# A change to a kernel

A Trainium2 kernel in raw Bass. Each change is traced through the code before it is run; then its result is given, and at the end why.

## The inputs

From the reference program:

~~~python
D_MODEL = 1024
BATCH = 1
SEQ = 256
DEPTH = 2
DEC_BATCH = 8
DEC_SEQ = 8
PAST_LEN = 2048
PAGE_SIZE = 128
N_EVEN = (DEPTH + 1) // 2
N_ODD = DEPTH // 2
N_MLA_HEADS = 8
Q_LORA = 256
KV_LORA = 256
D_NOPE = 64
D_ROPE = 32
D_V = 64
ROPE_BASE = 10000.0
MLA_SCALE = (D_NOPE + D_ROPE) ** -0.5
SWA_GROUPS = ((128, 1), (512, 4), (2048, 16))
N_SWA_GROUPS = 3
SWA_HEADS_PER_GROUP = 4
N_SWA_HEADS = N_SWA_GROUPS * SWA_HEADS_PER_GROUP
SWA_HEAD_DIM = 128
SWA_SCALE = SWA_HEAD_DIM ** -0.5
N_BUCKETS = 32
MAX_DISTANCE = 2048
IN_ATTN = Q_LORA + KV_LORA + D_ROPE + 3 * N_SWA_HEADS * SWA_HEAD_DIM
OUT_ATTN = N_MLA_HEADS * D_V + SWA_HEADS_PER_GROUP * SWA_HEAD_DIM
D_CONV = D_MODEL
CONV_WIDTH = 3
N_MEM = 256
N_MEM_HEADS = 4
MEM_HEAD_DIM = D_MODEL // N_MEM_HEADS
MEM_SCALE = MEM_HEAD_DIM ** -0.5
N_KEYS = 128
N_EXPERTS = N_KEYS * N_KEYS
N_PEER_HEADS = 8
D_KEY = 256
D_KEY_HALF = D_KEY // 2
TOPK = 16
PEER_BLOCK = 128
Q_BLOCK = 128
LN_EPS = 1e-5
~~~

The reference program's inputs, by name, type and shape:

~~~text
x_prompt: float32 [1, 256, 1024]
x_sample: float32 [8, 8, 1024]
cache_mla: float32 [1, 160, 128, 288]
page_table: int32 [8, 16]
cache_swa_w128: float32 [1, 8, 128, 2, 4, 128]
cache_swa_w512: float32 [1, 8, 512, 2, 4, 128]
cache_swa_w2048: float32 [1, 8, 2048, 2, 4, 128]
state_conv: float32 [1, 8, 2, 1024]
cache_mem_kv: float32 [2, 8, 256, 2, 4, 256]
mem_prompt: float32 [1, 256, 1024]
attn_w_in: float32 [1, 1024, 5152]
mla_q_norm: float32 [1, 256]
mla_kv_norm: float32 [1, 256]
mla_w_uq: float32 [1, 256, 768]
mla_w_uk: float32 [1, 256, 8, 64]
mla_w_uv: float32 [1, 256, 8, 64]
attn_w_out: float32 [1, 1024, 1024]
rel_bias: float32 [32, 12]
conv_w_in: float32 [1, 1024, 3072]
conv_w: float32 [1, 3, 1024]
conv_w_out: float32 [1, 1024, 1024]
mem_wq: float32 [2, 1024, 1024]
mem_wk: float32 [2, 1024, 1024]
mem_wv: float32 [2, 1024, 1024]
mem_wo: float32 [2, 1024, 1024]
ln_mix_g: float32 [2, 1024]
ln_mix_b: float32 [2, 1024]
ln_mem_g: float32 [2, 1024]
ln_mem_b: float32 [2, 1024]
ln_ffn_g: float32 [2, 1024]
ln_ffn_b: float32 [2, 1024]
peer_wq: float32 [2, 1024, 2048]
peer_subkeys: float32 [2, 8, 2, 128, 128]
peer_u: float32 [2, 16384, 1024]
peer_v: float32 [2, 16384, 1024]
~~~

## The kernel

This version passes the check below. Parts that the changes do not touch are left out, as marked.

~~~python
import math
import numpy as np
import concourse.bass as bass
from concourse import mybir
from contextlib import ExitStack, contextmanager
F32 = mybir.dt.float32
I32 = mybir.dt.int32
U32 = mybir.dt.uint32
ALU = mybir.AluOpType
ACT = mybir.ActivationFunctionType
AX = mybir.AxisListType.X
ds = bass.ds
STAGES = []
P = 128
D = 1024
KC = D // P
SEQ = 256
DEC_B, DEC_S = 8, 8
T = SEQ + DEC_B * DEC_S
TILES = [(0, 128), (128, 128), (256, 64)]
PROMPT_TILES = TILES[:2]
DEPTH = 2
# ... lines 23 to 25 left out
Q_LORA = KV_LORA = 256
NOPE, ROPE, D_V = 64, 32, 64
MLA_H = 8
MLA_SCALE = (NOPE + ROPE) ** -0.5
MLA_ROW = KV_LORA + ROPE
PAGE_ROW = KV_LORA + MLA_ROW
PAGE_PARTS = 12
# ... lines 33 to 35 left out
SWA_GROUPS = ((128, 1), (512, 4), (2048, 16))
# ... lines 37 to 40 left out
N_MEM, MEM_H, MEM_D = 256, 4, 256
# ... lines 42 to 60 left out
def wait(eng, sem, n):
    if not isinstance(n, int) or n > 0:
        eng.wait_ge(sem, n)
class Chain:
    def __init__(self, eng, sem, start=0):
        self.eng, self.sem, self.n, self.start = eng, sem, 0, start
# ... lines 67 to 70 left out
class Kernel:
    def __init__(self, nc, ctx, io):
        self.nc, self.ctx, self.io = nc, ctx, io
        self.copied = ctx.enter_context(nc.semaphore("swa_copied"))
        self.by_dist_stored = ctx.enter_context(nc.semaphore("by_dist_stored"))
        self.bias_spread = ctx.enter_context(nc.semaphore("bias_spread"))
        self.bias_tabled = ctx.enter_context(nc.semaphore("bias_tabled"))
        self.window_stored = ctx.enter_context(nc.semaphore("window_stored"))
        self.mem_keys_landed = [ctx.enter_context(nc.semaphore(f"mem_keys_landed{n}")) for n in range(4)]
        self.mem_values_landed = [ctx.enter_context(nc.semaphore(f"mem_values_landed{n}")) for n in range(4)]
        self.first_landed = ctx.enter_context(nc.semaphore("first_landed"))
        self.query_landed = ctx.enter_context(nc.semaphore("query_landed"))
        self.table_landed = ctx.enter_context(nc.semaphore("table_landed"))
        self.queries_zeroed, self.n_zeroed = ctx.enter_context(nc.semaphore("queries_zeroed")), 0
        self.final_landed, self.final_var, self.final_root, self.final_normed, self.final_stored = [
            ctx.enter_context(nc.semaphore(f"final_{n}")) for n in ("landed", "var", "root", "normed", "stored")]
        self.wq_landed = [ctx.enter_context(nc.semaphore(f"wq_landed{n}")) for n in range(4)]
        self.pages_early = ctx.enter_context(nc.semaphore("pages_early"))
        self.pages_later = ctx.enter_context(nc.semaphore("pages_later"))
        self.bias_landed = ctx.enter_context(nc.semaphore("bias_landed"))
# ... lines 91 to 96 stand in the diff
        self.held, self.bank, self.blocks, self.bank_size = [], 0, 0, 36
        names = [f"rows_landed{g}" for g in range(GATHERING)]
        self.gathered = {n: ctx.enter_context(nc.semaphore(n)) for n in names}
        self.first_sem = max(s.num for s in self.gathered.values()) + 1
        self.ps = ctx.enter_context(nc.psum_tensor("ps", [P, 8, 512], F32))
# ... lines 102 to 104 left out
        self.xT = self.sb(ctx, "xT", [P, KC, T])
        self.first_weights = self.h[:, :, :].rearrange("p i d -> p (i d)")[:, 0:KC * 272].rearrange("p (c n) -> p c n", c=KC)
    def sb(self, ctx, name, shape, dt=F32, side="left"):
        return ctx.enter_context(self.nc.sbuf_tensor(name, shape, dt, side=side))
    def plan_copies(self):
        io, pieces, zero_rows = self.io, [], []
# ... lines 111 to 123 left out
    def copy_some(self, eng, n):
        for _ in range(min(n, len(self.copies) - self.n_copied)):
            dst, src = self.copies[self.n_copied]
            eng.dma_start(dst, src).then_inc(self.copied, 16)
            self.n_copied += 1
    def store_zero_rows(self, eng):
        for dst, src in self.zero_rows:
            eng.dma_start(dst, src).then_inc(self.copied, 16)
    def sem(self, name):
        num = self.first_sem + self.bank * self.bank_size + len(self.held)
        assert len(self.held) < self.bank_size
        self.held.append(self.nc.alloc_semaphore(name=name, num=num))
        return self.held[-1]
    @contextmanager
    def block(self):
        STAGES.append(self.held[0].name if self.held else "-")
        if self.blocks >= 2:
            first = self.first_sem + (self.bank + 1) % 3 * self.bank_size
            self.nc.sync.sem_clear(range(first, first + self.bank_size))
# ... lines 143 to 146 left out
        self.held, self.bank, self.blocks = [], (self.bank + 1) % 3, self.blocks + 1
def start_stage(k):
    nc, io = k.nc, k.io
    with ExitStack() as ctx:
# ... lines 151 to 154 left out
        jobs = []
# ... lines 156 to 180 left out
        def _(act):
            for n, (_, rows, dst, t0, half) in enumerate(jobs):
                act.wait_ge(turned, n + 1)
                bank = k.ps[:, n % 2, :].rearrange("p (j t) -> p j t", j=4)
                act.activation(dst[:, half * 4:half * 4 + 4, t0:t0 + rows], bank[:, :, 0:rows],
                               ACT.Copy).then_inc(bank_free, 1)
def gemm_stage(k, name, jobs, beside=None, copies=(), slots=2, ahead=None, room=None, first_slot=0, behind=None):
    nc = k.nc
    with ExitStack() as ctx:
        ring = k.sb(ctx, name + "_w", [P, slots, KC * 512]) if room is None else room
        landed = [k.sem(f"{name}_w_landed{s}") for s in range(slots)]
# ... lines 192 to 229 left out
        def _(pe):
            for kind, aT, w, chunk, out, pairs, base in plan():
                kc = aT.shape[1]
                def product(i):
# ... lines 234 to 306 left out
    def __init__(self, k, ctx, name, slots, tile=None, first_slot=0):
        self.k, self.slots, self.ahead, self.first_slot = k, slots, 0, first_slot
        self.tile = k.sb(ctx, name + "_w", [P, slots, KC * 512]) if tile is None else tile
# ... lines 310 to 313 left out
        src = w[:, (2 * i + n % 2) * chunk:(2 * i + n % 2 + 1) * chunk].rearrange("(c p) n -> p c n", p=P)
# ... lines 315 to 317 left out
    def load_ahead(self, sp, job, free=None):
        self.k.n_ahead += 16
        self.next_ahead = self.k.n_ahead
        kept, self.first_slot = self.first_slot, self.first_slot if free is None else self.next_slot
# ... lines 322 to 330 left out
def joined_stage(k, name, ring, out_job, norm, mid=(), last=(), turn_at=0, memT=None, copies=(), zeros_behind=None, head=None, beside=None, next_job=None, rest=None, beside_loads=None):
    nc = k.nc
    gain_src, shift_src = norm
    units = [(job, i) for job in ([out_job] if out_job else []) + list(mid) + list(last)
             for i in range(job[2].shape[1] // job[3] // 2)]
# ... lines 336 to 338 left out
    with ExitStack() as ctx:
# ... lines 340 to 343 left out
        NR = ring.slots
        w_landed = [k.sem(f"{name}_w_landed{s}") for s in range(NR)]
        chunk_done, bank_free = k.sem(name + "_chunk_done"), k.sem(name + "_bank_free")
        landed, mem_landed = k.sem(name + "_landed"), k.sem(name + "_mem_landed")
# ... lines 348 to 360 left out
        first = 1 if head is not None else 2 if ring.ahead else 0
# ... lines 362 to 562 left out
    def __init__(self, k, job, banks, landed, due, regions):
        self.k, self.regions, self.banks, self.landed, self.due = k, regions, banks, landed, due
        _, self.aT, self.w, self.chunk, _ = job
        self.pieces = {}
        for s, region, c0, n in regions:
            for i in range(n):
                self.pieces[s, c0 + i] = region[:, i * self.chunk:(i + 1) * self.chunk]
# ... lines 570 to 574 left out
    def place(self, name):
        if self.landed[1] is None:
            self.landed[1] = self.k.sem(name + "_second_landed")
        self.tile_done, self.tile_taken = self.k.sem(name + "_tile_done"), self.k.sem(name + "_tile_taken")
# ... lines 579 to 593 left out
    def take(self, dve, s, i):
        dve.wait_ge(self.tile_done, 2 * s + i + 1)
        x = self.k.x[:, i, s * self.chunk:(s + 1) * self.chunk]
        dve.scalar_tensor_tensor(out=x, in0=x, scalar=ALPHA, in1=self.k.ps[:, self.banks[i], :],
                                 op0=ALU.mult, op1=ALU.add).then_inc(self.tile_taken, 1)
# ... lines 599 to 601 left out
        t0, rows = TILES[2]
# ... lines 603 to 608 left out
        rows = TILES[2][1]
# ... lines 610 to 615 left out
    def __init__(self, k, layer, front, ring, out_job, norm):
        self.k, self.ring, self.norm, self.done = k, ring, norm, len(TILES) * layer
        _, self.aT, _, self.chunk, _ = out_job
        rows = front[:, 4 * D:6 * D]
        self.gain, self.shift = rows[:, 0:D], rows[:, D:2 * D]
    def place(self, ctx, name):
        k = self.k
        self.stats = k.sb(ctx, name + "_norm_stats", [P, 3, 2, 6])
        self.mv = k.sb(ctx, name + "_norm_mean_var", [P, 3, 2])
        self.rstd = k.sb(ctx, name + "_norm_rstd", [P, 3])
        self.tile_done = k.sem(name + "_tile_done")
        self.turned, self.taken = k.sem(name + "_norm_turned"), k.sem(name + "_taken")
    def load(self, sp):
        for dst, src in zip((self.gain, self.shift), self.norm):
            sp.dma_start(dst, bass.AP(src.tensor, src.offset, [[0, P], [1, D]])).then_inc(self.k.final_landed, 16)
    def product(self, pe, i):
        k, (t0, rows) = self.k, TILES[i]
        for s in range(2):
            if i == 0:
                pe.wait_ge(k.w_ahead[s], self.ring.ahead)
            for c in range(KC):
                mm = pe.matmul(k.ps[:, 4 * s + i, :], self.aT[:, c, t0:t0 + rows], self.ring.view(s, KC, self.chunk)[:, c, :],
                               start=c == 0, stop=c == KC - 1)
        mm.then_inc(self.tile_done, 1)
    def product_of_halves(self, pe, i):
        k, (t0, rows) = self.k, TILES[i]
# ... lines 642 to 647 left out
        k, rows = self.k, TILES[i][1]
        pe.wait_ge(k.final_normed, self.done + i + 1)
        for half in range(2):
# ... lines 651 to 658 left out
        k, rows = self.k, TILES[i][1]
# ... lines 660 to 662 left out
        k, (t0, rows) = self.k, TILES[i]
        for half in range(2):
# ... lines 665 to 669 left out
        k, rows = self.k, TILES[2][1]
# ... lines 671 to 675 left out
        k, rows = self.k, TILES[i][1]
# ... lines 677 to 687 left out
        for half in range(2):
# ... lines 689 to 701 left out
    def __init__(self, k, front, g, b, y):
        self.k, self.y, self.sources, self.done = k, y, (g, b), len(TILES) * DEPTH
        rows = front[:, 4 * D:]
        self.gain, self.shift = rows[:, 0:D], rows[:, D:2 * D]
        self.stats = rows[:, 2 * D:2 * D + 36].rearrange("p (i h n) -> p i h n", i=3, h=2)
        self.mv = rows[:, 2 * D + 36:2 * D + 42].rearrange("p (i n) -> p i n", i=3)
        self.rstd = rows[:, 2 * D + 42:2 * D + 45]
    def load(self, sp):
        for n, src in enumerate(self.sources):
            sp.dma_start((self.gain, self.shift)[n], bass.AP(src.tensor, src.offset, [[0, P], [1, D]])).then_inc(self.k.final_landed, 16)
    def vector(self, dve, link, i):
        k, rows = self.k, TILES[i][1]
        x, stats, mv, rstd = k.x[0:rows, i, :], self.stats[0:rows, i], self.mv[0:rows, i], self.rstd[0:rows, i:i + 1]
        link(dve.scalar_tensor_tensor(out=x, in0=x, scalar=ALPHA, in1=k.h[0:rows, i, :], op0=ALU.mult, op1=ALU.add))
        for half in range(2):
# ... lines 717 to 727 left out
        k, rows = self.k, TILES[i][1]
        act.wait_ge(k.final_var, self.done + i + 1)
        act.activation(self.rstd[0:rows, i:i + 1], self.rstd[0:rows, i:i + 1], ACT.Sqrt).then_inc(k.final_root, 1)
    def store(self, sp, i):
        k, rows = self.k, TILES[i][1]
        sp.wait_ge(k.final_normed, self.done + i + 1)
        sp.dma_start(self.y[i], k.x[0:rows, i, :]).then_inc(k.final_stored, 16)
# ... lines 735 to 753 left out
def attend_prompt(k, name, units, cols, scale, mask_scales, beside=None, room=None):
# ... lines 755 to 767 left out
        o_ready, o_taken = k.sem(name + "_o_ready"), k.sem(name + "_o_taken")
        block = ctx.enter_context(k.block())
        U = len(units)
# ... lines 771 to 825 left out
                dve.scalar_tensor_tensor(out=dst, in0=src, scalar=mask_scales, in1=units[u]["bias"],
                                         op0=ALU.mult, op1=ALU.add).then_inc(s_read, 1) \
# ... lines 828 to 839 left out
            def take(u):
                dve.wait_ge(o_ready, u + 1)
                for b, dst in enumerate(units[u]["outs"]):
                    last = dve.tensor_copy(dst, k.ps[:, 6 + u % 2, b * P:(b + 1) * P])
                last.then_inc(o_taken, 1)
# ... lines 845 to 872 left out
    def __init__(self, k, qT):
        self.k, self.qT, self.heads = k, qT, qT.shape[1]
        flat = k.h[:, :, :].rearrange("p i d -> p (i d)")[:, 0:DEC_B * self.heads * PAD]
        self.tile = flat.rearrange("p (u a q) -> p u a q", u=DEC_B, a=self.heads)
# ... lines 877 to 889 left out
        GROUPS = DEC_B // GB
# ... lines 891 to 900 left out
        o_taken, o_turned, out_done = k.sem(name + "_o_taken"), k.sem(name + "_o_turned"), k.sem(name + "_out_done")
        early = a.get("early")
# ... lines 903 to 912 left out
            def load_keys(u):
                for j in range(NPART):
                    m = u * NPART + j
                    if m < a["keys_ahead"]:
                        continue
                    wait(sp, k_used, m - KS + 1)
                    a["load_keys"](sp, u, j, m % KS).then_inc(k_landed[m % KS], 16)
# ... lines 920 to 1074 left out
    def __init__(self, k, ctx, e):
        self.k, self.e = k, e
        self.wq = k.sb(ctx, "qs_wq", [P, 2, MLA_H * (NOPE + 2 * ROPE)])
        self.wuk = k.sb(ctx, "qs_wuk", [P, 2, MLA_H * NOPE])
        self.csT = k.sb(ctx, "qs_csT", [P, 2, T])
        self.gq, self.gkv = k.sb(ctx, "lt_gq", [P, Q_LORA]), k.sb(ctx, "lt_gkv", [P, KV_LORA])
        self.cs = k.sb(ctx, "lt_cs", [P, 3, 2, 16])
    def load(self, sp):
        k, io = self.k, self.k.io
        for dst, src in ((self.gq, io["mla_q_norm"]), (self.gkv, io["mla_kv_norm"])):
# ... lines 1085 to 1094 left out
    nc, io = k.nc, k.io
# ... lines 1096 to 1107 left out
        rows = e["rows"]
# ... lines 1109 to 1174 left out
    io = k.io
# ... lines 1176 to 1192 left out
def query_stage(k, e, weights, pages, bias):
    nc, io = k.nc, k.io
    with ExitStack() as ctx:
# ... lines 1196 to 1272 left out
        def _(dve):
            dve.wait_ge(k.query_landed, weights.due)
            for g in range(2):
                dve.wait_ge(rope_made, g + 1)
                wait(dve, rope_taken, g)
                for v in range(2):
                    last = dve.tensor_tensor(out=rot[:, v, :], in0=k.ps[:, 4 + 2 * g + v, 0:T], in1=csT[:, v, :], op=ALU.mult)
# ... lines 1280 to 1294 left out
def mla_values_stage(k, e):
    nc, io = k.nc, k.io
    with ExitStack() as ctx:
        wuv = e["wuv"]
        made = k.sem("mv_made")
# ... lines 1300 to 1315 left out
class BiasByDistance:
    def __init__(self, k, ctx):
        self.k = k
        self.rows = 3 * (N_BUCKETS + 1)
        self.hot = k.sb(ctx, "bs_hot", [self.rows, N_DIST])
        self.byd = k.sb(ctx, "bs_by_dist", [3 * SWA_H, N_DIST])
        self.rel = k.sb(ctx, "bs_rel", [self.rows, 3 * SWA_H])
        self.chunks = [(c, min(512, N_DIST - c)) for c in range(0, N_DIST, 512)]
    def place(self):
        self.made = self.k.sem("bs_made")
    def load(self, sp):
        k, io = self.k, self.k.io
# ... lines 1328 to 1334 left out
    def vector(self, dve):
        for n, (c0, w) in enumerate(self.chunks):
            dve.wait_ge(self.made, n + 1)
            dve.tensor_copy(self.byd[:, c0:c0 + w], self.k.ps[0:3 * SWA_H, 2 + n, 0:w])
    def store(self, pool):
        k = self.k
        pool.dma_start(k.io["bias_by_dist"].rearrange("g h n -> (g h) n"), self.byd[:, :]).then_inc(k.by_dist_stored, 16)
    def spread(self, pool):
        k, io = self.k, self.k.io
# ... lines 1344 to 1347 left out
class BiasTables:
    first = 16 * (4 * DEC_S + 24)
    count = first + 16 * SWA_H * (PACK - 1)
    def __init__(self, k, Bp, Bs):
        self.k, self.Bp, self.Bs = k, Bp, Bs
        self.zeroed = k.sem("bs_zeroed")
    def gpsimd(self, pool):
# ... lines 1355 to 1377 left out
        pool.wait_ge(k.bias_tabled, BiasTables.first)
# ... lines 1379 to 1382 left out
class Stores:
    def __init__(self, begin, sem, due, ahead=None, queries=None):
        self.begin, self.sem, self.due, self.ahead, self.queries = begin, sem, due, ahead, queries
# ... lines 1386 to 1391 left out
    def gpsimd(self, pool):
        if self.queries:
            self.queries(pool)
    def tensor(self, pe, u):
# ... lines 1396 to 1402 stand in the diff
        block = ctx.enter_context(k.block())
        if stores:
            @block.sync
            def _(sp):
# ... lines 1407 to 1412 stand in the diff
                    mm = pe.transpose(k.ps[0:src.shape[1], n % 4, j * P:j * P + rows], src, k.ident[0:rows, 0:rows])
                mm.then_inc(turned, 1)
        @block.scalar
        def _(act):
            for n, (srcs, rows, dst) in enumerate(jobs):
                act.wait_ge(turned, n + 1)
                src = k.ps[0:srcs[0].shape[1], n % 4, :].rearrange("p (j t) -> p j t", j=4)[:, 0:len(srcs), 0:rows]
                act.activation(dst, src, ACT.Copy).then_inc(taken, 1)
def even_mixer(k, oT, out_job, next_job, rooms):
    nc, io = k.nc, k.io
    w_in = io["attn_w_in"][0]
    first = Q_LORA + KV_LORA + ROPE
    with ExitStack() as ctx:
        e = {"oT": oT}
        with ExitStack() as c1:
            rows = e["rows"] = k.sb(c1, "e_rows", [P, 3, MLA_ROW])
# ... lines 1429 to 1438 left out
            pages = LatentPages(k, c1, e)
            with ExitStack() as cb:
                bias = BiasByDistance(k, cb)
                with ExitStack() as c2:
# ... lines 1443 to 1445 left out
                    def behind(sp):
                        bias.load(sp)
                        weights.load(sp)
                        pages.load_table(sp)
                        k.copy_some(sp, DEC_B)
                    gemm_stage(k, "lat", [("tok", k.xT, w_in[:, 0:first], 272, e["latent"])], behind=behind,
                               room=e["ring"][:, 0:2 * KC * 512].rearrange("p (a n) -> p a n", a=2),
# ... lines 1453 to 1460 stand in the diff
            kT = k.sb(c1, "e_kT", [P, 12, T])
            e["bias_s"] = k.sb(c1, "e_bias_s", [P, SWA_KEYS])
            arena = k.sb(c1, "e_arena", [P, 15360])
            room = swa_room(arena, e["ring"])
            with ExitStack() as c2:
                kv = arena[:, 0:9216].rearrange("p (i n) -> p i n", i=3)
# ... lines 1467 to 1475 left out
                early = EarlyProjection(k, out_job, (4, 6), [k.first_landed, None], (64, 32), [
# ... lines 1477 to 1486 left out
                queries = PackedQueries(k, swa_qT)
                units = []
                for qb in range(2):
                    n = (qb + 1) * P
                    for h in range(SWA_H):
                        scores, keys = [], []
                        for g in range(3):
                            q = swa_qT[:, 4 * g + h, qb * P:(qb + 1) * P]
                            for kb in range(qb + 1):
# ... lines 1496 to 1498 left out
                                keys.append((c0, [kv[:, kb, v0:v0 + P]]))
                        units.append({"scores": scores, "keys": keys, "bias": Bp[:, h, qb, :, 0:n],
                                      "outs": [e["oT"][:, 4 + h, qb * P:(qb + 1) * P]]})
                attend_prompt(k, "swp", units, 3 * SEQ, 1.0, SWA_SCALE, Stores(
                    lambda sp: store_windows(k, kv, sp), k.window_stored, 0,
                    None, queries.gpsimd), e["ring"][:, 0:4608])
# ... lines 1505 to 1511 stand in the diff
        s, p = (hf[:, 1024 * i:1024 * (i + 1)].rearrange("p (a e n) -> p a e n", a=2, e=2) for i in range(2))
        pT = hf[:, 2048:3072].rearrange("p (a j n) -> p a j n", a=2, j=4)
        stat = k.sb(ctx, "mlp_stat", [P, 2, 4, 2])
        scored, s_read, max_ready = k.sem("mlp_scored"), k.sem("mlp_s_read"), k.sem("mlp_max")
# ... lines 1516 to 1521 stand in the diff
        def keys(u):
            return (units[u][0] + 1) * P
        def queries(u):
            return slice(units[u][0] * P, (units[u][0] + 1) * P)
        def score_banks(u):
# ... lines 1527 to 1533 stand in the diff
        @block.tensor
        def _(pe):
            def scores(u):
                pair, n, qs = units[u][1], keys(u), queries(u)
# ... lines 1538 to 1554 left out
                        j = half * nk + kb
                        mm = pe.transpose(k.ps[:, 4 + u % 2, j * P:(j + 1) * P], p[:, u % 2, half, kb * P:(kb + 1) * P], k.ident[:, :])
                mm.then_inc(turned, 1)
            def values(u):
                pair, nk = units[u][1], keys(u) // P
                pe.wait_ge(pT_ready, u + 1)
                wait(pe, o_taken, u - 1)
                for kb in range(nk):
                    for half in range(2):
                        h = 2 * pair + half
                        mm = pe.matmul(k.ps[64 * half:64 * half + 64, 6 + u % 2, 0:P],
                                       e["vp"][:, kb, D_V * h:D_V * (h + 1)], pT[:, u % 2, half * nk + kb, :],
                                       start=kb == 0, stop=kb == nk - 1)
                mm.then_inc(o_ready, 1)
            scores(0)
# ... lines 1570 to 1579 stand in the diff
            link = Chain(dve, chain)
            def maxima(u):
                n = keys(u)
# ... lines 1583 to 1605 left out
        def _(act):
            def exps(u):
# ... lines 1608 to 1610 left out
                for half in range(2):
                    last = act.activation(p[:, u % 2, half, 0:n], s[:, u % 2, half, 0:n], ACT.Exp,
                                          bias=stat[:, u % 2, 1, half:half + 1], scale=MLA_SCALE,
                                          accum_out=stat[:, u % 2, 2, half:half + 1])
                last.then_inc(exp_done, 1)
            def take(u):
                act.wait_ge(o_ready, u + 1)
                act.activation(e["oT"][:, units[u][1], queries(u)], k.ps[:, 6 + u % 2, 0:P], ACT.Copy).then_inc(o_taken, 1)
            exps(0)
            for u in range(U):
                n = 2 * keys(u)
                act.wait_ge(turned, u + 1)
                wait(act, o_ready, u - 1)
                act.activation(pT[:, u % 2].rearrange("p j n -> p (j n)")[:, 0:n], k.ps[:, 4 + u % 2, 0:n], ACT.Copy).then_inc(pT_ready, 1)
                if u + 1 < U:
# ... lines 1626 to 1631 stand in the diff
        self.k, self.e = k, e
        ring, part = e["ring"], 4 * PAGE_ROW
        starts = [0, part, 4 * KC * 512 - 2 * part, 4 * KC * 512 - part, 2 * part, 3 * part, 4 * part]
        self.parts = [ring[:, c:c + part].rearrange("p (j n) -> p j n", j=4) for c in starts]
        self.q = ring[:, 5 * part:5 * part + 2 * DEC_B * MLA_H * DEC_S].rearrange("p (c u h s) -> p c u h s", c=2, u=DEC_B, h=MLA_H)
        self.mask = k.sb(ctx, "ms_mask", [P, DEC_S])
        self.table = ring[:, 11904:11904 + DEC_B * N_PAGES].bitcast(I32)
    def load_table(self, sp):
        io, landed = self.k.io, self.k.table_landed
        sp.dma_start(self.table[:, :], bass.AP(io["page_table"].tensor, 0, [[0, P], [1, DEC_B * N_PAGES]])).then_inc(landed, 16)
        sp.dma_start(self.mask[0:64, :], io["causal_new"]).then_inc(landed, 16)
    def load_early(self, sp):
        sp.wait_ge(self.k.table_landed, 32)
        for n in PARTS_EARLY:
            self.load_part(sp, self.parts[n], self.k.pages_early, self.numbers(sp, n))
# ... lines 1647 to 1652 stand in the diff
        sp.dma_start(self.e["ring"][:, 3 * KC * 512:].rearrange("p (c n) -> p c n", c=KC),
                     self.k.io["attn_w_in"][0][:, first + 3 * GW:first + 3 * GW + 512].rearrange("(c p) n -> p c n", p=P)
                     ).then_inc(self.k.first_landed, 16)
# ... lines 1656 to 1659 left out
    def load_part(self, sp, pages, landed, page_numbers):
        for j, page in enumerate(page_numbers):
            sp.dma_start(pages[:, j, :],
                         self.k.io["mla_pages"][ds(page, 1)].rearrange("a p c -> (a p) c")).then_inc(landed, 16)
def mla_sample(k, e, latent):
    nc, io = k.nc, k.io
    with ExitStack() as ctx:
# ... lines 1667 to 1672 left out
        half = PAST // 2
# ... lines 1674 to 1677 left out
        landed = [k.sem(f"mls_landed{i}") for i in range(PAGE_PARTS)]
# ... lines 1679 to 1682 left out
        o_taken, o_turned, out_done = k.sem("mls_o_taken"), k.sem("mls_o_turned"), k.sem("mls_out_done")
        block = ctx.enter_context(k.block())
        C, PG = 3, 3
# ... lines 1686 to 1691 left out
        def _(sp):
# ... lines 1693 to 1696 left out
            for n in range(FIRST_PART, 4 * DEC_B):
                wait(sp, v_used, n - PAGE_PARTS + 1)
                latent.load_part(sp, slot(n), landed[n % PAGE_PARTS], latent.numbered.pop(n))
                if n + len(PARTS_NUMBERED_AHEAD) < 4 * DEC_B:
                    latent.numbered[n + len(PARTS_NUMBERED_AHEAD)] = latent.numbers(sp, n + len(PARTS_NUMBERED_AHEAD))
                if n % 4 == 3:
# ... lines 1703 to 1708 stand in the diff
        @block.tensor
        def _(pe):
            def wait_part(n):
# ... lines 1712 to 1715 left out
                else:
                    pe.wait_ge(landed[n % PAGE_PARTS], 64 * ((n - FIRST_PART) // PAGE_PARTS + 1))
            def q(u, t):
                return latent.q[:, t, u].rearrange("p h s -> p (h s)")
            def score(u):
                for c in range(2):
                    idx = C * u + c
                    pages = [slot(4 * u + 2 * r + c) for r in range(2)]
# ... lines 1724 to 1730 left out
                    for part in range(4):
                        for r in range(2):
                            bank = k.ps[64 * r:64 * r + 64, idx % 4, :].rearrange("p (a b) -> p a b", a=4)
# ... lines 1734 to 1755 left out
            def values(u):
                pe.wait_ge(pT_ready, PG * u + 2)
                wait(pe, o_taken, u)
# ... lines 1759 to 1786 left out
        def _(act):
# ... lines 1788 to 1792 left out
            for u in range(DEC_B):
                wait(act, v_used, 4 * u)
                for g in range(PG):
                    act.wait_ge(p_turned, PG * u + g + 1)
                    bank = k.ps[:, 4 + (PG * u + g) % 2, :]
# ... lines 1798 to 1867 left out
def swa_sample(k, e, queries, kT, room, ahead, early):
    io = k.io
# ... lines 1870 to 1890 left out
    def values(slot, kk, h):
# ... lines 1892 to 1913 left out
class Memory:
    def __init__(self, k, layer, front):
        io = k.io
        self.layer = layer
        sizes = [4 * D, KC * N_MEM, 8 * T, 8 * T]
        kv, mem, oT, qT = [front[:, sum(sizes[:i]):sum(sizes[:i + 1])] for i in range(4)]
        self.weights = kv.rearrange("p (c n) -> p c n", c=KC)
        self.kv = kv.rearrange("p (i n) -> p i n", i=2)
        self.T = mem.rearrange("p (c n) -> p c n", c=KC)
        self.oT, self.qT = [x.rearrange("p (a t) -> p a t", a=8) for x in (oT, qT)]
        self.queries = ("feat", k.xT, io["mem_wq"][layer], 512, self.qT[:, :, :].rearrange("p a t -> p (a t)"))
# ... lines 1925 to 1930 stand in the diff
        self.k, self.layer = k, layer
        self.S = ctx.enter_context(k.nc.sbuf_tensor(f"p{layer}e_S", [P, N_KEYS, T - P], F32, side="right"))
        self.flat = self.S[:, :, :].rearrange("p a t -> p (a t)")
        n = KC * 512
        self.wq = [self.flat[:, i * n:(i + 1) * n].rearrange("p (c n) -> p c n", c=KC) for i in range(4)]
        self.memory_keys = self.flat[:, 0:2 * n].rearrange("p (u a m) -> p u a m", u=4, a=2 * MEM_H)
        self.memory_values = self.flat[:, 2 * n:4 * n].rearrange("p (u i d) -> p u i d", u=4, i=2)
        self.ring = self.flat[:, 4 * n:6 * n].rearrange("p (a n) -> p a n", a=2)
    def load(self, sp, n):
        src = self.k.io["peer_wq"][self.layer][:, n * 512:(n + 1) * 512].rearrange("(c p) n -> p c n", p=P)
        sp.dma_start(self.wq[n], src).then_inc(self.k.wq_landed[n], 16)
class MemoryCaches:
    def __init__(self, k, layer, room, keys_early=0, values_early=0):
        self.k, self.layer, self.keys, self.values = k, layer, room.memory_keys, room.memory_values
        self.keys_early, self.values_early = keys_early, values_early
    def load_keys(self, sp, u, slot):
        return sp.dma_start(self.keys[:, slot, :, :], self.k.io["mem_kT"][self.layer, u])
    def load_values(self, sp, u, slot):
        src = self.k.io["cache_mem_kv"][self.layer, u, :, 1].rearrange("(i p) h d -> p i (h d)", p=P)
        return sp.dma_start(self.values[:, slot, :, :], src)
    def load_early(self, sp):
        for u in range(self.keys_early):
            self.load_keys(sp, u, u).then_inc(self.k.mem_keys_landed[u], 16)
        for u in range(self.values_early):
            self.load_values(sp, u, u).then_inc(self.k.mem_values_landed[u], 16)
    def load_ahead(self, sp):
        for u in range(self.keys_early, 4):
            self.load_keys(sp, u, u).then_inc(self.k.mem_keys_landed[u], 16)
        for u in range(self.values_early, 4):
            self.load_values(sp, u, u).then_inc(self.k.mem_values_landed[u], 16)
def memory_attention(k, memory, ring, caches):
    nc, io, layer = k.nc, k.io, memory.layer
    n_ = f"m{layer}"
    qT, oT, mkv = memory.qT, memory.oT, memory.kv
    with ExitStack() as ctx:
        keys, cache = caches.keys, caches.values
        queries = PackedQueries(k, qT)
        with ExitStack() as c1:
# ... lines 1969 to 1975 stand in the diff
                for h in range(MEM_H):
                    units.append({
                        "scores": [(0, N_MEM, [(qT[:, 2 * h + c, qs], kT[:, 2 * h + c, :]) for c in range(2)])],
                        "bias": None,
# ... lines 1980 to 1988 stand in the diff
            o_tok = k.sb(c1, n_ + "_so", [P, PACK * MEM_D])
            qst = queries.tile
            def scores(u, part, slot):
                yield 0, 0, N_MEM, True, [[(qst[:, u, 2 * h + c, :], keys[:, slot, 2 * h + c, :]) for c in range(2)]
# ... lines 1993 to 2010 left out
class Convolution:
    def __init__(self, k, ctx, prod, cT):
        self.k, self.prod, self.cT = k, prod, cT
        self.up = k.sb(ctx, "c_up", [P, 8, SEQ + 2])
        self.us = k.sb(ctx, "c_us", [P, 8, DEC_B, DEC_S + 2])
        self.state = k.sb(ctx, "c_state", [2 * DEC_B, D])
        self.taps = k.sb(ctx, "c_taps", [3, D])
        self.tapT = k.sb(ctx, "c_tapT", [P, 8, 3])
        self.tail = k.sb(ctx, "c_tail", [P, 8, 32])
        self.tail_tok = k.sb(ctx, "c_tail_tok", [18, D])
        self.landed, self.turned, self.taken = k.sem("c_landed"), k.sem("c_turned"), k.sem("c_taken")
        self.zeroed, self.u_ready, self.chain = k.sem("c_zeroed"), k.sem("c_u_ready"), k.sem("c_chain")
        self.tail_ready, self.tail_turned, self.tail_taken = k.sem("c_tail_ready"), k.sem("c_tail_turned"), k.sem("c_tail_taken")
        self.stored = k.sem("c_stored")
    def sync(self, sp):
        io = self.k.io
        sp.dma_start(self.state[:, :], io["state_conv"][0].rearrange("b s d -> (b s) d")).then_inc(self.landed, 16)
        sp.dma_start(self.taps[:, :], io["conv_w"][0]).then_inc(self.landed, 16)
    def sync_last(self, sp):
        io = self.k.io
# ... lines 2031 to 2036 left out
    def tensor(self, pe):
        k = self.k
        pe.wait_ge(self.landed, 32)
# ... lines 2040 to 2044 left out
        pe.wait_ge(self.taken, 2)
# ... lines 2046 to 2061 left out
        for half in range(2):
            act.activation(self.tail_tok[:, half * 512:(half + 1) * 512], self.k.ps[0:18, half, :],
                           ACT.Copy).then_inc(self.tail_taken, 1)
    def vector(self, dve, chunk_taken, before):
# ... lines 2066 to 2069 left out
        for half in range(2):
            c0, kept = 4 * half, 8 * half
# ... lines 2072 to 2074 left out
            for c in range(4):
                last = dve.tensor_tensor(out=us[:, c0 + c, :, 2:],
# ... lines 2077 to 2079 left out
            for step in range(3):
                for c in range(c0, c0 + 4):
# ... lines 2082 to 2084 left out
                    for o, i_ in zip(outs, ins):
                        if step == 0:
                            last = dve.tensor_scalar(out=o, in0=i_, scalar1=w, scalar2=None, op0=ALU.mult)
                        else:
                            last = dve.scalar_tensor_tensor(out=o, in0=i_, scalar=w, in1=o, op0=ALU.mult, op1=ALU.add)
# ... lines 2090 to 2093 left out
        for half in range(2):
# ... lines 2095 to 2097 left out
def peer(k, layer, room, front, before, next_keys=None, final=None):
    nc, io, name = k.nc, k.io, f"p{layer}e"
    H2 = 2 * PEER_H
    CHUNKS, BLOCKS, QB = 4, 4, 5
    STEPS = N_KEYS
    TD, D0 = T - P, P
    TG = 4
    GROUPS = TD // TG
# ... lines 2106 to 2115 left out
    with ExitStack() as ctx:
        pqT = k.sb(ctx, f"p{layer}_qT", [P, H2, T])
        S = room.S
# ... lines 2119 to 2144 left out
        half = cut_off(2 * HK).bitcast(U32).rearrange("p (a n) -> p a n", a=2)
# ... lines 2146 to 2159 left out
        landed = k.sem(name + "_landed")
# ... lines 2161 to 2192 left out
        def _(sp):
            def load_u(i):
                if i < STEPS:
                    if i >= NU:
                        sp.wait_ge(dotted, i - NU + 1)
                    sp.dma_start(ur[:, i % NU, :, :], io["peer_uT"][layer, i]).then_inc(u_landed[i % NU], 16)
            def load_v(i):
                if i < STEPS:
                    if i >= NV:
                        sp.wait_ge(v_used, i - NV + 1)
                    sp.dma_start(vr[:, i % NV, :], io["peer_v"][layer, i * P:(i + 1) * P]).then_inc(v_landed[i % NV], 16)
# ... lines 2204 to 2206 left out
            sp.dma_start(subT, io["peer_subT"][layer]).then_inc(landed, 16)
            sp.dma_start(iota[:, :], bass.AP(io["iota"].tensor, 0, [[0, P], [1, N_KEYS]])).then_inc(landed, 16)
# ... lines 2209 to 2215 stand in the diff
                    load_v((i - VALUES_FROM) // 2)
            for i in range(STEPS - LAST_SPREAD):
                load_u(LAST_SPREAD + i)
# ... lines 2219 to 2226 left out
            if next_keys is not None:
# ... lines 2228 to 2231 left out
                sp.dma_start(gf[:, 0:KC * N_MEM].rearrange("p (c n) -> p c n", c=KC), io["mem_T"]).then_inc(k.w_ahead[1], 16)
# ... lines 2233 to 2247 left out
        def _(dve):
# ... lines 2249 to 2277 left out
            def choose(i, n):
# ... lines 2279 to 2301 left out
                for a in range(2):
                    last = dve.tensor_tensor(out=hots[a], in0=iota[0:n, 0:TOPK].unsqueeze(1).to_broadcast([n, HK, TOPK]),
# ... lines 2304 to 2307 left out
                for a in range(2):
                    hot4 = (cand, cand2)[a][0:n]
                    last = dve.tensor_tensor(out=hot4, in0=hot4,
# ... lines 2311 to 2420 left out
        def _(act):
            def take_q(b, t0, n):
                act.wait_ge(q_done, (b if t0 == 0 else CHUNKS * BLOCKS + b) + 1)
                bank = q_bank(b if t0 == 0 else CHUNKS * BLOCKS + b)
# ... lines 2425 to 2519 left out
        def _(pe):
# ... lines 2521 to 2593 left out
            pe.wait_ge(before.taken, 2)
            for b in range(CHUNKS * BLOCKS):
# ... lines 2596 to 2598 left out
                if b == BLOCKS:
                    pe.wait_ge(before.taken, 8)
# ... lines 2601 to 2620 left out
            pe.wait_ge(weight_ready, GROUPS)
# ... lines 2622 to 2628 left out
def decode_step(nc, io):
    with ExitStack() as ctx:
        k = Kernel(nc, ctx, io)
        start_stage(k)
        rooms = ctx.enter_context(ExitStack())
        y = [io["y_prompt"][0, 0:P], io["y_prompt"][0, P:SEQ], io["y_sample"].rearrange("b s d -> (b s) d")]
        norm_of = {kind: [(io[f"ln_{kind}_g"][layer], io[f"ln_{kind}_b"][layer]) for layer in range(DEPTH)]
                   for kind in ("mix", "mem", "ffn")}
# ... lines 2637 to 2649 stand in the diff
            memory_attention(k, memory, ring, MemoryCaches(k, 0, room))
        peer(k, 0, room, front, NormBeforeExperts(k, 0, front, ring, memory.out, norm_of["mem"][0]), io["mem_wk"][1])
        rooms.close()
        with ExitStack() as c1:
            memory = Memory(k, 1, front)
            with ExitStack() as c2:
# ... lines 2656 to 2658 left out
                with ExitStack() as c3:
                    prod = k.sb(c3, "c_prod", [P, 24, T])
                    convolution = Convolution(k, c3, prod, cT)
                    joined_stage(k, "nf0", ring, None, norm_of["ffn"][0], mid=[memory.keys],
                                 last=[("feat", k.xT, io["conv_w_in"][0], 512,
                                        prod[:, :, :].rearrange("p a t -> p (a t)"))],
                                 turn_at=1, memT=memory.T, copies=(0, 0, 2, 2, 2, 2, 2, 1),
# ... lines 2666 to 2670 left out
                joined_stage(k, "nx1", ring, conv_out, norm_of["mix"][1],
                             mid=[memory.values], last=[memory.queries], turn_at=1,
                             copies=(0, 0, 2, 2, 2, 2), beside_loads=(2, caches.load_early))
# ... lines 2674 to 2679 left out
        with ExitStack() as c1:
            block = c1.enter_context(k.block())
            @block.scalar
            def _(act):
                k.copy_some(act, len(k.copies))
                act.wait_ge(k.copied, 16 * (len(k.copies) + len(k.zero_rows)))
def constants():
    pos = np.concatenate([np.arange(SEQ), np.tile(PAST + np.arange(DEC_S), DEC_B)]).astype(np.float32)
    half = ROPE // 2
# ... lines 2689 to 2708 left out
def layouts(inputs):
# ... lines 2710 to 2723 left out
    near, mid, far = (inputs[f"cache_swa_w{w}"][0] for w, _ in SWA_GROUPS)
    far = far.reshape(DEC_B, 8, 16, 16, 2, SWA_H, SWA_D)[:, :, :, 0:DEC_S].reshape(DEC_B, 8 * P, 2, SWA_H, SWA_D)
    rows = np.concatenate([near, mid, far], axis=1)
# ... lines 2727 to 2730 left out
    keys = inputs["cache_mem_kv"][:, :, :, 0].reshape(DEPTH, DEC_B, N_MEM, MEM_H, 2, P)
# ... lines 2732 to 2752 left out
    arrays, io = {}, {}
# ... lines 2754 to 2767 left out
        io[n] = nc.dram_tensor("in_" + n, a.shape, _mybir.dt.from_np(a.dtype), kind="ExternalInput").ap()
    for n, shape in OUTPUTS:
        io[n] = nc.dram_tensor("out_" + n, shape, _mybir.dt.float32, kind="ExternalOutput").ap()
    for n, shape in SCRATCH:
        io[n] = nc.dram_tensor("scratch_" + n, shape, _mybir.dt.float32, kind="Internal").ap()
# ... lines 2773 to 2775 left out
~~~

## The check

Each version is built for the chip and then run in the instruction-level simulator with its race detector on. The run must end, and the outputs must be finite and agree with the reference within bounds. A version can fail by a data race, a semaphore race, a deadlock, NaN or inf, wrong values, a read of memory that it has not written, or a refusal by the build. The simulator fills memory that was never written with NaN and refuses most reads of bytes that still belong to an earlier tile.

## Change 1, to the kernel above

~~~diff
--- before.py
+++ after.py
@@ -91,6 +91,8 @@
         self.w_ahead = [ctx.enter_context(nc.semaphore(f"w_ahead{n}")) for n in range(2)]
         self.n_ahead = 0
         self.keys_landed = [ctx.enter_context(nc.semaphore(f"keys_landed{n}")) for n in range(SWA_KEY_SLOTS)]
+        self.mem_keys_stored = ctx.enter_context(nc.semaphore("mem_keys_stored"))
+        self.mem_keys_back = ctx.enter_context(nc.semaphore("mem_keys_back"))
         self.mem_kv_stored = ctx.enter_context(nc.semaphore("mem_kv_stored"))
         self.zeros = self.sb(ctx, "zeros", [P, 512])
         (self.copies, self.zero_rows), self.n_copied = self.plan_copies(), 0
@@ -1396,7 +1398,7 @@
         pass
     def scalar(self, act, u):
         pass
-def turn_stage(k, name, jobs, stores=None):
+def turn_stage(k, name, jobs, stores=None, landed=None):
     nc = k.nc
     with ExitStack() as ctx:
         turned, taken = k.sem(name + "_turned"), k.sem(name + "_taken")
@@ -1407,6 +1409,8 @@
                 stores(sp)
         @block.tensor
         def _(pe):
+            if landed:
+                pe.wait_ge(*landed)
             for n, (srcs, rows, dst) in enumerate(jobs):
                 wait(pe, taken, n - 3)
                 for j, src in enumerate(srcs):
@@ -1453,8 +1457,11 @@
                                ahead=(k.first_weights, k.first_landed, 16))
                     latent_stage(k, e, weights, bias)
                     query_stage(k, e, weights, pages, bias)
-                mla_prompt(k, e, pages, bias)
+                kept = c1.enter_context(ExitStack())
+                memory_keys = MemoryKeysBeside(k, kept)
+                mla_prompt(k, e, pages, bias, memory_keys)
             mla_sample(k, e, pages)
+            kept.close()
             mla_values_stage(k, e)
         with ExitStack() as c1:
             swa_qT = k.sb(c1, "e_swa_qT", [P, 12, T])
@@ -1505,7 +1512,48 @@
             begun = Ring(k, c1, "nx0", 4, e["ring"][:, :].rearrange("p (a n) -> p a n", a=4), first_slot=1)
             swa_sample(k, e, queries, kT, room, lambda sp: begun.load_ahead(sp, next_job), early)
     return begun, early
-def mla_prompt(k, e, pages, bias):
+class MemoryKeysBeside:
+    COLS = 256
+    CHUNKS = D // COLS
+    GROUPS = 2 * CHUNKS
+    def __init__(self, k, kept):
+        self.k = k
+        self.rows = k.sb(kept, "mk_rows", [P, 2, D], side="right")
+    def place(self, ctx):
+        k = self.k
+        self.T = k.sb(ctx, "mk_T", [P, KC, N_MEM], side="right")
+        self.w = k.sb(ctx, "mk_w", [P, 2, KC, self.COLS], side="right")
+        self.mem_landed = k.sem("mk_mem_landed")
+        self.w_landed = [k.sem(f"mk_w_landed{s}") for s in range(2)]
+        self.made, self.taken = k.sem("mk_made"), k.sem("mk_taken")
+    def load_mem(self, sp):
+        sp.dma_start(self.T[:, :, :], self.k.io["mem_T"]).then_inc(self.mem_landed, 16)
+    def load_weights(self, sp, q):
+        if q >= 2:
+            sp.wait_ge(self.made, 2 * (q - 1))
+        src = self.k.io["mem_wk"][0][:, q * self.COLS:(q + 1) * self.COLS].rearrange("(c p) n -> p c n", p=P)
+        sp.dma_start(self.w[:, q % 2, :, :], src).then_inc(self.w_landed[q % 2], 16)
+    def store(self, sp):
+        sp.dma_start(self.k.io["mem_kv_prompt"][0, 0, :, 0].rearrange("(i p) h d -> p i (h d)", p=P),
+                     self.rows[:, :, :]).then_inc(self.k.mem_keys_stored, 16)
+    def bank(self, g):
+        return self.k.ps[:, 6 + (g + 1) % 2, 256:256 + self.COLS]
+    def product(self, pe, g):
+        q, i = divmod(g, 2)
+        if g == 0:
+            pe.wait_ge(self.mem_landed, 16)
+        if i == 0:
+            pe.wait_ge(self.w_landed[q % 2], 16 * (q // 2 + 1))
+        wait(pe, self.taken, g - 1)
+        for c in range(KC):
+            mm = pe.matmul(self.bank(g), self.T[:, c, i * P:(i + 1) * P], self.w[:, q % 2, c, :],
+                           start=c == 0, stop=c == KC - 1)
+        mm.then_inc(self.made, 1)
+    def take(self, act, g):
+        q, i = divmod(g, 2)
+        act.wait_ge(self.made, g + 1)
+        act.activation(self.rows[:, i, q * self.COLS:(q + 1) * self.COLS], self.bank(g), ACT.Copy).then_inc(self.taken, 1)
+def mla_prompt(k, e, pages, bias, memory_keys):
     nc = k.nc
     hf = k.h[:, :, :].rearrange("p i d -> p (i d)")
     with ExitStack() as ctx:
@@ -1516,6 +1564,7 @@
         exp_done, p_ready, chain = k.sem("mlp_exp"), k.sem("mlp_p_ready"), k.sem("mlp_chain")
         turned, pT_ready = k.sem("mlp_turned"), k.sem("mlp_pT_ready")
         o_ready, o_taken = k.sem("mlp_o_ready"), k.sem("mlp_o_taken")
+        memory_keys.place(ctx)
         block = ctx.enter_context(k.block())
         units = [(qb, pair) for qb in range(2) for pair in range(MLA_H // 2)]
         U = len(units)
@@ -1527,7 +1576,15 @@
             return k.ps[:, 2 * (u % 2):2 * (u % 2) + 2, 0:keys(u)]
         @block.sync
         def _(sp):
+            memory_keys.load_mem(sp)
+            memory_keys.load_weights(sp, 0)
             pages.load_later(sp)
+            memory_keys.load_weights(sp, 1)
+            for q in range(2, memory_keys.CHUNKS):
+                memory_keys.load_weights(sp, q)
+            pages.number_ahead(sp)
+            sp.wait_ge(memory_keys.taken, memory_keys.GROUPS)
+            memory_keys.store(sp)
         @block.gpsimd
         def _(pool):
             bias.spread(pool)
@@ -1570,10 +1627,12 @@
             scores(1)
             for u in range(U):
                 if u > 0:
+                    memory_keys.product(pe, u - 1)
                     values(u - 1)
                 turn(u)
                 if u + 2 < U:
                     scores(u + 2)
+            memory_keys.product(pe, U - 1)
             values(U - 1)
         @block.vector
         def _(dve):
@@ -1626,6 +1685,8 @@
                     exps(u + 1)
                 if u > 0:
                     take(u - 1)
+                    memory_keys.take(act, u - 1)
+            memory_keys.take(act, U - 1)
             take(U - 1)
 class LatentPages:
     def __init__(self, k, ctx, e):
@@ -1647,6 +1708,7 @@
     def load_later(self, sp):
         for n in PARTS_LATER:
             self.load_part(sp, self.parts[n], self.k.pages_later, self.numbers(sp, n))
+    def number_ahead(self, sp):
         self.numbered = {n: self.numbers(sp, n) for n in PARTS_NUMBERED_AHEAD}
     def load_projection(self, sp):
         first = Q_LORA + KV_LORA + ROPE
@@ -1703,6 +1765,7 @@
                     load_new(n // 4)
             sp.wait_ge(v_used, 4 * (DEC_B - 1))
             latent.load_projection(sp)
+            sp.wait_ge(k.mem_keys_stored, 16)
         @block.gpsimd
         def _(pool):
             pool.memset(mask[64:128, :], DISALLOWED).then_inc(masked, 1)
@@ -1925,6 +1988,10 @@
         self.keys = ("tok", self.T, io["mem_wk"][layer], 512, self.kv[:, :, 0:D])
         self.values = ("tok", self.T, io["mem_wv"][layer], 512, self.kv[:, :, D:2 * D])
         self.out = ("tok", self.oT, io["mem_wo"][layer], 512, k.h)
+        self.io, self.keys_back = io, k.mem_keys_back
+    def load_keys(self, sp):
+        src = self.io["mem_kv_prompt"][0, 0, :, 0].rearrange("(i p) h d -> p i (h d)", p=P)
+        sp.dma_start(self.kv[:, :, 0:D], src).then_inc(self.keys_back, 16)
 class ExpertRoom:
     chunks = 4
     def __init__(self, k, ctx, layer):
@@ -1969,7 +2036,8 @@
             kT = k.sb(c1, n_ + "_kT", [P, 8, N_MEM])
             turn_stage(k, n_ + "kturn", [
                 ([mkv[:, i, (4 * half + j) * P:(4 * half + j + 1) * P] for j in range(4)], P,
-                 kT[:, 4 * half:4 * half + 4, i * P:(i + 1) * P]) for i in range(2) for half in range(2)])
+                 kT[:, 4 * half:4 * half + 4, i * P:(i + 1) * P]) for i in range(2) for half in range(2)],
+                landed=(k.mem_keys_back, 16) if layer == 0 else None)
             units = []
             for qb in range(2):
                 qs = slice(qb * P, (qb + 1) * P)
@@ -1980,9 +2048,10 @@
                         "keys": [(kb * P, [mkv[:, kb, D + (2 * h + c) * P:D + (2 * h + c + 1) * P] for c in range(2)])
                                  for kb in range(2)],
                         "outs": [oT[:, 2 * h + c, qs] for c in range(2)]})
+            first = 1 if layer == 0 else 0
             attend_prompt(k, n_ + "p", units, N_MEM, MEM_SCALE, 1.0, Stores(
-                lambda sp: sp.dma_start(io["mem_kv_prompt"][layer, 0].rearrange("(i p) c h d -> p i (c h d)", p=P),
-                                        mkv[:, :, :]).then_inc(k.mem_kv_stored, 16),
+                lambda sp: sp.dma_start(io["mem_kv_prompt"][layer, 0, :, first:].rearrange("(i p) c h d -> p i (c h d)", p=P),
+                                        mkv[:, :, first * D:]).then_inc(k.mem_kv_stored, 16),
                 k.mem_kv_stored, 16 * (layer + 1), caches.load_ahead, queries.gpsimd))
         with ExitStack() as c1:
             s, pT = k.sb(c1, n_ + "_ss", [P, N_MEM]), k.sb(c1, n_ + "_spT", [P, 2, P])
@@ -2209,7 +2278,7 @@
             for i in range(LAST_SPREAD):
                 load_u(i)
                 if i == NU - 1 and layer == 0:
-                    k.copy_some(sp, 3)
+                    k.copy_some(sp, 6)
                 if i == VALUES_FROM:
                     sp.wait_ge(chosen, 3)
                 if 0 <= i - VALUES_FROM < 2 * NV and (i - VALUES_FROM) % 2 == 0:
@@ -2637,13 +2706,13 @@
         with ExitStack() as c1:
             oT = k.sb(rooms, "e_oT", [P, 8, T], side="right")
             attention_out = ("tok", oT, io["attn_w_out"][0], 512, k.h)
-            begun, early = even_mixer(k, oT, attention_out, ("tok", k.xT, io["mem_wk"][0], 512, k.h), rooms)
+            begun, early = even_mixer(k, oT, attention_out, ("tok", k.xT, io["mem_wv"][0], 512, k.h), rooms)
             front = k.sb(ctx, "front", [P, 11 * D])
             memory = Memory(k, 0, front)
             with ExitStack() as c2:
                 joined_stage(k, "nx0", begun, None, norm_of["mix"][0],
-                             mid=[memory.keys, memory.values], last=[memory.queries], turn_at=2, memT=memory.T,
-                             copies=(0, 0, 0, 2, 0, 3), zeros_behind=5, rest=early)
+                             mid=[memory.values], last=[memory.queries], turn_at=1, memT=memory.T,
+                             copies=(0, 0, 0, 2), zeros_behind=3, rest=early, beside_loads=(2, memory.load_keys))
             rooms.close()
             room = ExpertRoom(k, rooms, 0)
             ring = Ring(k, c1, "nm0", 2, room.ring)
~~~

### Trace

1. The diff, hunk by hunk.
- Kernel init: new semaphores `mem_keys_stored`, `mem_keys_back`.
- `turn_stage`: optional `landed` wait at the head of the PE stream.
- `even_mixer`: `mk_rows` [P,2,1024] on the right side, kept until after `mla_sample`.
- `MemoryKeysBeside`: `mk_T`, `mk_w` (two slots), five stage semaphores, PSUM banks 6 and 7 at columns 256:512, a store to `mem_kv_prompt[0,0,:,0]`.
- `mla_prompt`: SP loads and store; PE `product(u-1)` before `values(u-1)`; ACT `memory_keys.take`.
- `number_ahead` split out of `load_later`.
- `mla_sample`: SP ends on `mem_keys_stored >= 16`.
- `Memory.load_keys`: reads the keys back into `kv[:, :, 0:D]`.
- `memory_attention`: the key turn awaits `mem_keys_back`; layer 0 stores the value half only.
- `peer`: 6 copies in place of 3.
- `decode_step`: `next_job` takes `mem_wv`; `nx0` loses the keys job, with new `turn_at`, `copies`, `zeros_behind`, `beside_loads`.

2. Semaphore count. `mla_prompt` prints scored, s_read, max_ready, exp_done, p_ready, chain, turned, pT_ready, o_ready, o_taken: ten. Five more give 15, against `bank_size` 36. `place` runs before `k.block()`, so they fall in this stage's bank. The assert holds.

3. Weight slots. CHUNKS = 4, GROUPS = 8 = U. Chunk q goes to slot q % 2. Chunk 2 waits `made >= 2`: groups 0 and 1, the readers of slot 0, are complete. Chunk 3 waits `made >= 4`: groups 2 and 3, slot 1. PE waits `w_landed[0] >= 16` at g=0, `w_landed[1] >= 16` at g=2, `w_landed[0] >= 32` at g=4, `w_landed[1] >= 32` at g=6. Each semaphore has one DMA in flight at a time, because the second load follows `made`, which follows the first landing. The slots are closed in both directions.

4. Banks. `bank(g)` is `6 + (g + 1) % 2`: even g uses bank 7, odd g bank 6. `values(u)` and `take(u)` use `6 + u % 2`, columns 0:128. So product(g) shares its bank with values(g-1), take(g-1), values(g+1), take(g+1). The Trainium skill, "PSUM — Partial Sum Buffer", states that two engines on one bank and quadrant at once collide even at disjoint columns. All these accesses span 128 partitions, so each PE and ACT pair on a bank needs an order.

5. Streams. PE: scores0, scores1, turn0, scores2, product0, values0, turn1, scores3, product1, values1, turn2, and so on, ending turn7, product7, values7. ACT: exps0, pT0, exps1, pT1, exps2, take0, mk0, pT2, exps3, take1, mk1, pT3, ..., pT7, take6, mk6, mk7, take7. Here mk is `memory_keys.take`.

6. Does product(g) follow take(g-1), which reads the same bank? Its only wait on ACT is `wait(pe, self.taken, g - 1)`.
- g=0, bank 7: no earlier take in that bank.
- g=1, bank 6: `wait` skips n = 0. values0 wrote bank 6 columns 0:128 just before, and take0 reads them after `o_ready >= 1`. Between values0 and product1, PE runs turn1 and scores3. On ACT take0 stands after pT1 and exps2. turn1 comes before pT1 by `turned`, so it cannot depend on take0 without a cycle. scores3 overwrites banks 2 and 3, which the printed `s_read` name ties to the vector engine. The waits of `turn` and `scores` (lines 1538 to 1554) are left out. No printed line makes product1 wait on `o_taken >= 1`.
- g=4, bank 7: `taken >= 3` means mk2 finished, which stands after take2 on ACT. take3 reads bank 7 and stands after mk2, pT4, exps5. It is one step beyond the wait.
- g=7, bank 6: `taken >= 6` covers mk5 and take5; take6 reads bank 6 and is not covered.
The ACT read take(g-1) and the PE write product(g) share a bank with no order, for g = 1 to 7.

7. Could scores(g+2) supply the order indirectly? Its scores are consumed by maxima(g), and the `s` slot reuse reaches exps(g-2) or exps(g), both earlier on ACT than take(g-1) (pT(g), exps(g+1), take(g-1)). For g = 6 and 7 no `scores` call stands in between, since `u + 2 < U` fails; only turn(g) remains, which precedes pT(g) and hence take(g-1). In time the overlap is plausible: after turn(g), PE goes into eight 256-column matmuls while ACT works through pT(g), exps(g+1) and then take(g-1) with `o_ready >= g` already met.

8. The other pair: values(g+1) against mk(g), same bank. values(u) waits `pT_ready >= u+1` and `o_taken >= u-1`. For values1 (bank 7) against mk0: pT1 precedes mk0 on ACT and the `o_taken` wait is skipped. For values2 against mk1 (bank 6): pT2 and take0 both precede mk1. In general values(g+1) is preceded by product(g+1), waiting `taken >= g`, which covers mk(g-1) only. A second unordered pair on the same bank.

9. Written-bits. product(g) opens with `start=c == 0`, clearing bits across its bank. values(g-1) has ended its group earlier in PE order, and values(g+1) opens later with its own start. The same skill page states that matmuls start and complete in program order and that only bits, not data, are cleared. The groups never interleave, so the sums stay right.

10. Cycles. product(g) needs mk(g-2), which needs product(g-2) and take(g-2), after values(g-2), all earlier on PE. mk7 needs product7, which needs mk5. SP holds on `made >= 2` after issuing `load_later` and chunk 1, so PE lacks nothing. No cycle appears.

11. Rows and DRAM. mk writes `rows[:, i, q*256:(q+1)*256]` for i in 0,1 and q in 0..3: the whole tile. The store waits `taken >= 8`. `mla_sample` waits `mem_keys_stored >= 16` before `kept.close()` frees the tile and well before `load_keys` reads the DRAM range. The key turn waits `mem_keys_back >= 16`. The later store writes `c = 1` only, disjoint from the keys, still one DMA of 16, so `16 * (layer + 1)` is unchanged.

12. Space and legality. Right side growth is 8192 + 8192 + 16384 = 32768 bytes per partition. The other tiles of that stage are left out, so the total cannot be formed. `kept` opens after `bias` and closes after it, but on the other side. Matmul operands are SBUF fp32 with a 256-column output inside one bank; ACT copies PSUM to SBUF, which is legal.

13. `nx0` and copies. Copies fall from 5 to 2 and `peer` rises from 3 to 6; the sum is kept. The use of `turn_at`, `zeros_behind` and `beside_loads` lies in lines that are left out.

14. Weighing. The DRAM round trip, the weight slots, the semaphore counts and the accumulation groups close on printed lines. The space total is open and a refusal there would come first, but nothing printed shows one. What the printed lines do show is steps 6 and 8: PE writes to banks 6 and 7 unordered against ACT reads of other columns of the same bank, first values1 against mk0 in bank 7 and product1 against take0 in bank 6, then on every later trip. The missing order holds on every schedule. The forecast is a data race in the form of a PSUM bank conflict in `mla_prompt`.

Verdict before the run: it fails with a data race (chance of passing: 14 in 100).

### Result

The version failed with a data race.

~~~text
PsumBankConflict: PSUM bank conflict (core 0): Activation READ(ps) and the earlier PE WRITE(ps) both use PSUM bank 6, partitions 0-31, and nothing orders them: the earlier instruction is PE instruction #182 and engine Activation is only synchronized with PE instructions through #170.
Prior Instruction I-1319 :  PE Matmult out=[dt.float32@ps_set+3328:[[4096, 128], [1, 256]]] in=[dt.float32@mk_w_set+1792:[[4096, 128], [1, 256]], dt.float32@mk_T_set+1920:[[2048, 128], [1, 128]]] start_tensor_calc=False stop_tensor_calc=True tile_size=(128, 128) tile_position=(0, 0)  update:S[mk_made]++1
Current Instruction I-1577 : ACT Activation wait:S[mlp_o_ready]>=1 out=[dt.float32@e_oT_set:[[2560, 128], [1, 128]]] in=[dt.float32@ps_set+3072:[[4096, 128], [1, 128]], 0, 1, 0] func=ActivationFunctionType.Copy  update:S[mlp_o_taken]++1
~~~

## Trying a fix

Steps 6 and 8. The prior line's 3328 = 6*512+256 with mk_w_set+1792 and mk_T_set+1920 is the last matmul of `product(1)`, #182; the current line's 3072 is `take(0)`, synchronized only through #170. Pairing product(g) with values(g) in one bank orders both sides.

~~~diff
--- before.py
+++ after.py
@@ -1538,5 +1538,5 @@
                      self.rows[:, :, :]).then_inc(self.k.mem_keys_stored, 16)
     def bank(self, g):
-        return self.k.ps[:, 6 + (g + 1) % 2, 256:256 + self.COLS]
+        return self.k.ps[:, 6 + g % 2, 256:256 + self.COLS]
     def product(self, pe, g):
         q, i = divmod(g, 2)
@@ -1687,6 +1687,6 @@
                     take(u - 1)
                     memory_keys.take(act, u - 1)
+            take(U - 1)
             memory_keys.take(act, U - 1)
-            take(U - 1)
 class LatentPages:
     def __init__(self, k, ctx, e):
~~~

`take(g)` waits for `o_ready` from `values(g)`, after `product(g)`; the key take follows it. `product(g + 2)` waits `taken >= g + 1`, behind both reads. The swapped tail keeps this for unit 7. `start` in `values(g)` clears bits, not the finished key data, and no wait, semaphore or byte is added. The remaining risk is a fault hidden later, in `nx0`. Chance of passing: 80 in 100.

The patched version passed the check.

The patched version passed, so the reported conflict is gone and none shows behind it; it was not run on a chip. The patch cures the fault: each bank's product, `values` and two reads are ordered in both directions, with no wait added. It gives up one freedom: the last key take now follows `values(7)` and `take(7)`. Neither hunk was tested alone. No other printed place needs mending.

## Why change 1 failed

The Trainium skill, "PSUM — Partial Sum Buffer", gives the rule that decides the case: two engines on one bank and quadrant at once collide even at disjoint columns. On a chip an overlap in time gives status 1004 and mostly wrong reads. Before change 1 `values` was the printed writer there, and `wait(pe, o_taken, u - 1)` ordered it after `take(u - 2)`, the bank's previous reader. Change 1 put `product(g)` in the bank that `take(g - 1)` reads, while its only wait on ACT, `wait(pe, self.taken, g - 1)`, reaches no further than the two takes of unit g-2, and for g = 1 it is skipped.

The trace in hindsight. Steps 4 and 6 decided it. Step 4's "All these accesses span 128 partitions" is false for `values`: each of its matmuls writes 64 partitions, and only the two halves together cover 128. The conclusion stands, because `product`, `take` and `memory_keys.take` each cover all 128.

Step 7 says of scores(g+2) "Its scores are consumed by maxima(g)"; they belong to unit g+2, and unit g only used those banks before. Of the two pairs in step 14, the one in bank 6 comes first: product1 precedes values1 on PE and take0 precedes mk0 on ACT. The run stopped there, so step 8's pair was never reported; the patched version puts its two accesses in different banks.

Steps 6, 7 and 8 rested on the left-out waits of `turn` and `scores`; the message confirms no order for the bank 6 pair. Step 12's space doubt is settled, since the build went through. Step 13 rested on left-out lines; the patched version leaves that call unchanged and passed. Step 14 says that the DRAM round trip closes on printed lines, which is too much: the place where `joined_stage` issues `memory.load_keys` is among the left-out lines.

To carry over. When a new matmul group is placed in spare columns of a PSUM bank that another engine reads or writes, list every access of that bank by each engine. For each pair on different engines that shares a quadrant, find what orders it, in both directions: a wait, a wait together with the program order of the engines, or a barrier that drains the engines. Disjoint columns within one bank and quadrant give no protection.
